# A change to a kernel

A Trainium2 kernel in raw Bass. Each change is traced through the code before it is run; then its result is given, and at the end why.

## The inputs

From the reference program:

~~~python
D_MODEL = 1024
BATCH = 1
SEQ = 128
DEPTH = 2
DEC_BATCH = 1
DEC_SEQ = 256
PAST_LEN = 128
GRID_W = 64
HA = 4
DHA = 64
A_W = HA * 2 * DHA
POOL_WINDOWS = (2, 4, 8, 16)
POOL_G = 4
POOL_GC = 128
POOL_W = POOL_G * POOL_GC
HC = 8
KVC = 2
REPC = HC // KVC
DHC = 64
WINDOW = 128
C_W = HC * DHC
N_BRANCH = 3
BRANCH_W = 512
QBLK = 128
SPLITS = (A_W, A_W, A_W, POOL_W, C_W, KVC * DHC, KVC * DHC)
IN_W = sum(SPLITS)
ROPE_BASE = 10000.0
ROT_HALF = 32
D_FF = 2816
N_EXP = 8
TOP_K = 2
D_FF_E = 1408
N_DENSE = (DEPTH + 1) // 2
N_MOE = DEPTH // 2
EPS = 1e-6
NEG_INF = -1e30
kernel_name = "hybrid_diffusion_prefix_step"
F32 = jnp.float32
_drawn_inputs = setup_inputs
def setup_inputs(seed: int = 0) -> dict:
    key = jax.random.key(seed)
    ks = iter(jax.random.split(key, 40))
    def nrm(shape, scale=1.0):
        return jax.random.normal(next(ks), shape, F32) * scale
    def gain(shape):
        return 1.0 + nrm(shape, 0.05)
    D = D_MODEL
    return {
        "x_prompt": nrm((BATCH, SEQ, D)),
        "x_sample": nrm((DEC_BATCH, DEC_SEQ, D)),
        "cache_diff_k": nrm((DEC_BATCH, DEPTH, PAST_LEN, HA, 2, DHA)),
        "cache_diff_v": nrm((DEC_BATCH, DEPTH, PAST_LEN, HA, 2 * DHA)),
        "cache_win_k": nrm((DEC_BATCH, DEPTH, PAST_LEN, KVC, DHC)),
        "cache_win_v": nrm((DEC_BATCH, DEPTH, PAST_LEN, KVC, DHC)),
        "c": nrm((DEC_BATCH, D)),
        "c_ctx": nrm((D,)),
        "w_ada": nrm((DEPTH, D, 6 * D), 0.5 * D ** -0.5),
        "b_ada": nrm((DEPTH, 6 * D), 0.01),
        "norm1_g": gain((DEPTH, D)),
        "norm2_g": gain((DEPTH, D)),
        "w_in": nrm((DEPTH, D, IN_W), D ** -0.5),
        "w_gate": nrm((DEPTH, D, N_BRANCH * D), D ** -0.5),
        "lam_p": nrm((DEPTH, 4, DHA), 0.1),
        "subln_g": gain((DEPTH, 2 * DHA)),
        "w_pool": nrm((DEPTH, POOL_G, POOL_GC, POOL_GC), POOL_GC ** -0.5),
        "pool_scale": gain((DEPTH, POOL_W)),
        "sink": nrm((DEPTH, HC), 0.5),
        "w_branch": nrm((DEPTH, N_BRANCH, BRANCH_W, D), BRANCH_W ** -0.5),
        "w_out": nrm((DEPTH, D, D), D ** -0.5),
        "w_ff_gate": nrm((N_DENSE, D, D_FF), D ** -0.5),
        "w_ff_up": nrm((N_DENSE, D, D_FF), D ** -0.5),
        "w_ff_down": nrm((N_DENSE, D_FF, D), D_FF ** -0.5),
        "w_router": nrm((N_MOE, D, N_EXP), D ** -0.5),
        "w_ex_gate": nrm((N_MOE, N_EXP, D, D_FF_E), D ** -0.5),
        "w_ex_up": nrm((N_MOE, N_EXP, D, D_FF_E), D ** -0.5),
        "w_ex_down": nrm((N_MOE, N_EXP, D_FF_E, D), D_FF_E ** -0.5),
        "final_g": gain((D,)),
    }
def setup_inputs(seed=0):
    import zlib
    import numpy as np
    out = dict(_drawn_inputs(seed))
    spreads = {}
    factors = {'cache_win_k': 3.122,
     'cache_win_v': 3.073,
     'b_ada': 2.898,
     'subln_g': 4.454,
     'pool_scale': 4.079,
     'sink': 22.681,
     'norm2_g': 2.674}
    for name, (base, spread) in spreads.items():
        noise = np.random.default_rng([zlib.crc32(name.encode()), seed]).standard_normal(out[name].shape)
        drawn = base * np.exp(spread * noise) if base else spread * noise
        out[name] = __import__('jax').numpy.asarray(drawn.astype(out[name].dtype))
    for name, factor in factors.items():
        out[name] = (out[name] * factor).astype(out[name].dtype)
    return out
~~~

## The kernel

This version passes the check below. Parts that the changes do not touch are left out, as marked.

~~~python
import math
from contextlib import ExitStack
import numpy as np
import concourse.bass as bass
from concourse import mybir
F32 = mybir.dt.float32
F32R = mybir.dt.float32r
ALU = mybir.AluOpType
ACT = mybir.ActivationFunctionType
X = mybir.AxisListType.X
P = 128
D = 1024
KD = D // P
DEPTH = 2
BLK = 3
T = BLK * P
GRID_W = 64
HA, DHA = 4, 64
HC, KVC, DHC = 8, 2, 64
# ... lines 20 to 23 left out
IN_W = 3 * A_COLS + 512 + HC * DHC + 2 * KVC * DHC
# ... lines 25 to 32 left out
N_WIN = IN_W // 256
# ... lines 34 to 39 left out
CHUNKS = (512, 512, 384)
# ... lines 41 to 49 left out
assert ADA_AT[-1] == DEPTH * N_ADA // 2 and ADA_AT[4] % RING == 0 == sum(ADA_SLOTS[4:]) % RING
UNITS_AT = [ADA_AT[4] + N_MIX, ADA_AT[6] + 2 * N_MIX + N_HALF * UNIT]
BASE = (ADA_AT[2], UNITS_AT[0] + N_HALF * UNIT)
EARLY = ADA_SLOTS[0] - RING
ADA_STEPS = {2: tuple(range(10)), 3: tuple(range(10)), 4: (1, 3, 5, 7, 9, 10), 5: (1, 3, 5, 7, 9)}
# ... lines 55 to 64 stand in the diff
    ident = np.eye(P, dtype=np.float32)
    pool = np.zeros((P, 4, T + 2 * P), np.float32)
    def mean_minus_self(n, w):
        m = np.zeros((n, n), np.float32)
        for t in range(n):
            lo, hi = max(t - w // 2, 0), min(t + w - w // 2, n)
            m[lo:hi, t] = np.float32(1.0) / np.float32(hi - lo)
# ... lines 72 to 91 left out
    before = (q[:, None] < q[None, :]).astype(np.float32)
    slots = np.broadcast_to(np.arange(P, dtype=np.float32), (P, P))
# ... lines 94 to 100 left out
def prefix_step_kernel(nc, a, outs, const):
    y_prompt, y_sample, new_dk, new_dv, new_wk, new_wv = outs
    ctx = ExitStack()
    with ctx:
        top = [(nc.sbuf_base + 31) // 32 * 32]
        sb_end = nc.sbuf_base + nc.sbuf_bytes_remaining
        def at(name, cols, offset, dt=F32, shape=None):
            return nc.alloc_sbuf_tensor_at(name, [P] + list(shape or [cols]), dt, offset=offset)
        def place(name, shape, dt=F32):
            n = int(np.prod(shape)) * 4
            t = nc.alloc_sbuf_tensor_at(name, [P] + list(shape), dt, offset=top[0])
            top[0] += (n + 31) // 32 * 32
            return t
        def sem(name):
            return ctx.enter_context(nc.semaphore(name))
# ... lines 116 to 123 left out
        hhi = place("hhi", [KD, T], F32R)
        hlo_at = top[0]
        hlo = place("hlo", [KD, T], F32R)
# ... lines 127 to 130 left out
        oraw_at = top[0]
# ... lines 132 to 167 left out
        vtok = place("vtok", [BLK, 640])
        utok_at = top[0]
        utok = place("utok", [BLK, 512])
        qTA = place("qTA", [4, T])
# ... lines 172 to 178 stand in the diff
        pooled = at("pooled", 4 * T, utok_at, shape=[4, T])
        ebuf = at("ebuf", 4 * T, utok_at, shape=[2, 2, T])
        osq = at("osq", 4 * T, gbuf_at, shape=[4, T])
        ctxk = at("ctxk", 768, gbuf_at, shape=[768])
        kcd = at("kcd", 768, gbuf_at + 3072, shape=[BLK, 256])
        vrows = at("vrows", 2 * P, gbuf_at, shape=[DEPTH, P])
        lamrow = at("lamrow", 512, gbuf_at + 1024, shape=[DEPTH * 2, 2, DHA])
        lamprod = at("lamprod", 256, gbuf_at + 3072, shape=[DEPTH * 2, DHA])
# ... lines 187 to 210 left out
        NQ = MAX_TASKS + 2
        owner = at("owner", NQ * N_EXP, gbuf_at + 1536, shape=[NQ, N_EXP])
        by_task = at("by_task", BLK * NQ * N_EXP, gbuf_at + 1536 + 4 * NQ * N_EXP, shape=[BLK, NQ, N_EXP])
# ... lines 214 to 216 left out
        tk = at("tk", 6 * NQ, tk_at, shape=[6, NQ])
        rowx_at = tk_at + (24 * NQ + 31) // 32 * 32
        rowx = at("rowx", 2 * BLK * N_EXP, rowx_at, shape=[2, BLK, N_EXP])
        assert rowx_at + 8 * BLK * N_EXP <= oraw_at
# ... lines 221 to 227 stand in the diff
        mask = cst[:, C_MASK:C_ROPE].rearrange("p (i k) -> p i k", i=2)
        rope = cst[:, C_ROPE:C_TRI].rearrange("p (b c i) -> p b c i", b=2, c=2)
        tri = cst[:, C_TRI:C_POOL]
        ps = ctx.enter_context(nc.psum_tensor("ps", [P, 8, 512], F32))
# ... lines 232 to 234 left out
        hi_done, lo_done, mm_done = sem("hi_done"), sem("lo_done"), sem("mm_done")
# ... lines 236 to 242 left out
        sil_zeroed, silc_ready, pick_ready = sem("sil_zeroed"), sem("silc_ready"), sem("pick_ready")
        sqs_done, mod_done = sem("sqs_done"), sem("mod_done")
# ... lines 245 to 250 stand in the diff
        s_done, nmax_done, e_done, p_done = sem("s_done"), sem("nmax_done"), sem("e_done"), sem("p_done")
        tp_done, pt_evac, pv_done, o_evac = sem("tp_done"), sem("pt_evac"), sem("pv_done"), sem("o_evac")
# ... lines 253 to 281 left out
        def gate_slot(l, o, half, j):
            return BASE[l] + N_WIN + 6 * o + 3 * half + j + sum(ADA_SLOTS[2 * l + 2:2 * l + 2 + min(o, 2)])
# ... lines 284 to 294 left out
        def win_slot(l, s):
            return BASE[l] + s - (l == 0 and s < 3)
# ... lines 297 to 299 left out
        def ada_raw(n):
            if n < RING or n >= ADA_SLOTS[0]:
                return raw[:, n % RING, :]
            n -= RING
# ... lines 304 to 320 stand in the diff
            else:
                eng.wait_ge(raw_in[n % RING], more + 32 * raw_turn(n))
        block = ctx.enter_context(nc.Block())
        @block.sync
        def _(sp):
            def halves(n, dst, src, axis_cols=None):
                prior = n - RING if n >= ADA_SLOTS[0] + RING else n % RING if n >= ADA_SLOTS[0] else -1
                if prior in of_ada:
                    sp.wait_ge(mm_done, prior + 1)
                elif prior >= 0:
                    sp.wait_ge(lo_done, split_count(prior + 1))
                for i in range(2):
                    sp.dma_start(dst[i], src[i]).then_inc(early_in[n - RING] if RING <= n < ADA_SLOTS[0] else
                                                          raw_in[n % RING], 16)
            def k_by_cols(n, w, k, c0, width):
# ... lines 336 to 341 stand in the diff
                    d = raw[:, j, :].rearrange("p (w k c) -> p w k c", w=2, k=KD)
# ... lines 343 to 349 left out
                for dst, src in pieces:
                    sp.dma_start(dst, src).then_inc(raw_in[j], 16)
            def modulation(phase):
                for i in range(ADA_SLOTS[phase]):
                    l, c = divmod(ADA_AT[phase] + i, N_ADA // 2)
                    k_by_cols(ada_slot(phase, i), a["w_ada"][l], KD, 256 * c, 256)
# ... lines 356 to 359 left out
            for l in range(DEPTH):
# ... lines 361 to 367 stand in the diff
                    for half in range(2):
                        for j in range(2):
                            k_by_cols(gate_slot(l, o, half, j), a["w_gate"][l], KD,
                                      br * D + 512 * half + 256 * j, 256)
                        k_by_cols(branch_slot(l, o, half), a["w_branch"][l, br], 4, 512 * half, 512)
                for j in range(4):
                    k_by_cols(out_slot(l, j), a["w_out"][l], KD, 256 * j, 256)
                if l == 0:
                    n0 = UNITS_AT[l]
                    with sp.Fori(0, N_HALF) as u:
# ... lines 378 to 380 left out
                        for s in range(UNIT):
                            sp.wait_ge(lo_done, u * UNIT + split_count(n0 + s - RING + 1))
# ... lines 383 to 388 left out
            def expert_slot(w, s):
                j = s % MRAW
                if s < E_GU:
                    c, which, kh = s // 4, s % 4 // 2, s % 2
                    d = mraw[j][:, 0:E_USED[s]].rearrange("p (k c) -> p k c", k=4)
                    src = w[which][:, 4 * kh:4 * kh + 4, 512 * c:512 * c + CHUNKS[c]]
                else:
# ... lines 396 to 399 left out
                    src = w[2][:, f[0]:f[-1] + 1, :]
                sp.dma_start(d, src).then_inc(mraw_in[j], 16)
            for s in range(MRAW):
                if s < RING:
                    sp.wait_ge(lo_done, split_count(n0 + s - RING + 1))
                if s == RING:
                    sp.wait_ge(o_ready, 3 * DEPTH)
# ... lines 407 to 409 left out
            with sp.Fori(0, last) as q:
                w, after = [expert(sp.value_load(tasks[0:1, bass.ds(i, 1)], min_val=0, max_val=N_EXP - 1))
                            for i in (q, q + 1)]
                for s in range(MRAW, E_UNIT + MRAW):
                    sp.wait_ge(lo_done, q * E_UNIT + split_count(n0 + s - MRAW + 1))
                    expert_slot(w if s < E_UNIT else after, s % E_UNIT)
            w = expert(sp.value_load(tasks[0:1, bass.ds(last, 1)], min_val=0, max_val=N_EXP - 1))
            for s in range(MRAW, E_UNIT):
                sp.wait_ge(lo_done, last * E_UNIT + split_count(n0 + s - MRAW + 1))
# ... lines 419 to 494 left out
        def _(pe):
            def mm3(out, s, m, first, last, **kw):
                pe.matmul(out, s[0], m[0], start=first, stop=False, **kw)
                pe.matmul(out, s[0], m[1], start=False, stop=False, **kw)
                return pe.matmul(out, s[1], m[0], start=False, stop=last, **kw)
            def slot(n, k):
                return [w[:, n % RING, :].rearrange("p (k c) -> p k c", k=k) for w in (whi, wlo)]
            def ada_product(phase, i):
# ... lines 503 to 509 left out
                mm.then_inc(mm_done, 1)
            def ada_end(phase):
                n = 2 * ADA_SLOTS[phase]
                pe.wait_ge(ada_row, phase + 1)
                for c in range(2):
                    mm = pe.matmul(ps[:, 7, 256 + 32 * c:256 + 32 * c + n], adarow[:, c * P:(c + 1) * P], pick[:, 0:n],
                                   start=True, stop=True)
                mm.then_inc(ada_turned, 1)
# ... lines 518 to 538 left out
            def residual_turned(b):
                if b == 0:
                    pe.wait_ge(res_done, 16)
                for k in range(KD):
                    mm = pe.transpose(ps[:, 2 * b + k // 4, (k % 4) * P:(k % 4 + 1) * P],
# ... lines 544 to 594 stand in the diff
                pe.wait_ge(poolm_in, 16 * (l + 1))
                pe.wait_ge(tr_evac, N_TR * (l + 1))
                for g in range(4):
                    u = [utok[:, b, g * P:(g + 1) * P] for b in range(BLK)]
# ... lines 599 to 683 left out
            def wide(l, n, w, x):
# ... lines 685 to 698 left out
                mm.then_inc(mm_done, 1)
            def branch(l, o):
                for half in range(2):
                    i = 6 * l + 2 * o + half
                    for j in range(2):
                        n = gate_slot(l, o, half, j)
                        pe.wait_ge(lo_done, split_count(n + 1))
# ... lines 706 to 712 stand in the diff
                    n = branch_slot(l, o, half)
                    pe.wait_ge(lo_done, split_count(n + 1))
# ... lines 715 to 719 left out
                    w = slot(n, 4)
# ... lines 721 to 728 left out
                    mm.then_inc(mm_done, 1)
            def out_projection(l):
# ... lines 731 to 733 left out
                for half in range(2):
                    pe.wait_ge(merged_ready, 2 * l + half + 1)
                    for n in first:
                        if half == 0:
                            pe.wait_ge(lo_done, split_count(n + 1))
                        w = slot(n, KD)
                        for j in range(2):
# ... lines 741 to 743 left out
                            if half:
                                mm.then_inc((half_done, mm_done)[j], 1)
                for j in range(2, 4):
                    n = out_slot(l, j)
                    if l == 1 and j == 2:
                        pe.wait_ge(merge_done, 6 * DEPTH)
# ... lines 750 to 752 left out
                    pe.wait_ge(lo_done, split_count(n + 1))
# ... lines 754 to 931 left out
        def _(act):
            copy = ACT.Copy
            def hi(n):
                if n in of_ada:
                    return
                raw_wait(act, n)
                if n >= RING:
                    act.wait_ge(mm_done, n - RING + 1)
                act.activation(whi[:, n % RING, :], raw[:, n % RING, :], copy).then_inc(hi_done, 1)
            def ada_rows(phase):
                act.wait_ge(mm_done, ada_slot(phase, ADA_SLOTS[phase] - 1) + 1)
                act.activation(adarow[:, :], ps[:, 7, 0:256], copy).then_inc(ada_row, 1)
            def ada_end(phase):
                a0, a1 = ADA_AT[phase], ADA_AT[phase + 1]
                dst = turned[:, :, :, :].rearrange("p l n v -> p (l n v)")[:, 4 * a0:4 * a1]
                act.wait_ge(ada_turned, phase + 1)
                act.activation(dst.rearrange("p (i c v) -> p c i v", c=2, v=2),
                               ps[:, 7, 256:320].rearrange("p (c i v) -> p c i v", c=2, v=2)[:, :, 0:a1 - a0, :], copy
                               ).then_inc(ada_read, 1)
            def square(m0, m1):
                act.activation(macc[:, m0:m1, :], xT[:, m0:m1, :], ACT.Square).then_inc(sq_done, 1)
            def root(i):
                act.wait_ge(ssq_done, i + 1)
                act.activation(rcol[:, 0, :], ps[:, 4:4 + BLK, 0], ACT.Sqrt, scale=1.0 / D, bias=epsc[:, 0:1]).then_inc(rms_done, 1)
            def residual_turned(b):
                act.wait_ge(x2_tr, b + 1)
                act.activation(xtok2[:, b, :], ps[:, 2 * b:2 * b + 2, :].rearrange("p a c -> p (a c)"), copy).then_inc(x2_ev, 1)
            def modulate(i):
                l, which = i // 2, i % 2
                sh = (SH1, SH2)[which]
                for p in range(4):
# ... lines 963 to 967 left out
                    for v, t in ((0, slice(P, T)), (1, slice(0, P))):
                        act.activation(macc[:, k, t], macc[:, k, t], ACT.Identity,
                                       scale=amul[:, l, which, k, v:v + 1],
# ... lines 971 to 973 left out
                    if i < 3:
# ... lines 975 to 1022 stand in the diff
                act.activation(pooled[:, :, :], ps[:, 4:8, 0:T], copy).then_inc(pool_ev, 1)
            def pool_out(l):
                act.wait_ge(pooly_mm, l + 1)
                for g in range(4):
                    x = act.activation(oraw[:, g, :], ps[:, 4 + g, 0:T], copy, scale=cols[:, l, R_PS + g:R_PS + g + 1])
                    x.then_inc(chain_p, 1)
                act.wait_ge(chain_p, 4 * (l + 1))
                act.activation(ohi[:, :, :], oraw[:, :, :], copy).then_inc(oh_done, 1)
            def attention(l, kind):
# ... lines 1032 to 1043 left out
                def pt_copy(i):
# ... lines 1045 to 1049 left out
                    act.activation(pt[:, n % 2, 0:nk], ps[:, 4 + n % 2, 0:nk], copy).then_inc(pt_evac, 1)
                def o_copy(h):
# ... lines 1052 to 1058 stand in the diff
                exps(0)
                for t in range(12):
                    if t + 1 < 12:
                        exps(t + 1)
                    if t >= 10 and kind == 0:
                        hi(gate_slot(l, kind + 1, 0, t - 10))
# ... lines 1065 to 1075 left out
                if kind == 0:
                    act.activation(osq[:, :, :], oraw[:, :, :], ACT.Square).then_inc(osq_done, 1)
                    act.wait_ge(oss_done, l + 1)
                    act.activation(osq[:, 3, :], ps[:, 4, 0:T], ACT.Sqrt, scale=1.0 / P, bias=epsc[:, 0:1]).then_inc(orms_done, 1)
                else:
                    o_high(l, kind)
            def o_high(l, kind):
                if kind == 0:
                    act.wait_ge(on_done, l + 1)
                act.wait_ge(mm_done, branch_slot(l, kind, 1) + 1)
                act.activation(ohi[:, :, :], oraw[:, :, :], copy).then_inc(oh_done, 1)
            def gate_out(l, o, half, j):
                n = gate_slot(l, o, half, j)
                act.wait_ge(mm_done, n + 1)
# ... lines 1090 to 1092 left out
                act.activation(gbuf[:, 2 * j:2 * j + 2, :], pair(gate_pair(l, n)), ACT.Tanh, scale=0.5).then_inc(gate_evac, 1)
            def units():
                n0 = UNITS_AT[0]
                with act.Fori(0, N_HALF) as u:
                    def unit_hi(s):
                        act.wait_ge(raw_in[s % RING], u * (32 * UNIT // RING) + 32 * raw_turn(n0 + s))
                        act.wait_ge(mm_done, u * UNIT + (n0 + s - RING + 1))
                        used = len(DOWN[s - GU]) * D if GU <= s < UNIT else SLOT
                        act.activation(whi[:, s % RING, 0:used], raw[:, s % RING, 0:used], copy).then_inc(hi_done, 1)
                    for s in range(UNIT):
                        unit_hi(s + 2)
                        if s < GU:
                            act.wait_ge(mm_done, u * UNIT + (n0 + s + 1))
# ... lines 1106 to 1122 left out
            def expert_task(q, more):
# ... lines 1124 to 1141 left out
                act.activation(ysb[:, 0:512], ps[:, 4, :], copy).then_inc(ya_ev, 1)
            def experts():
                act.activation(fin[:, 1, 0:1], epsc[:, :], copy).then_inc(ya_ev, 1)
# ... lines 1145 to 1160 left out
            for r, src in ((R_BADA, a["b_ada"]), (R_N1, a["norm1_g"]), (R_N2, a["norm2_g"]), (R_PS, a["pool_scale"]),
                           (R_SUB, a["subln_g"])):
                n = src.shape[1] // P
                act.dma_start(vrows[r:r + n, :, :], src.rearrange("l (r c) -> r l c", c=P)).then_inc(init_in, 16)
            for r, src in ((R_C, a["c"][0]), (R_CTX, a["c_ctx"]), (R_FIN, a["final_g"])):
                n = src.shape[0] // P
                act.dma_start(vrows[r:r + n, 0, :], src.rearrange("(r c) -> r c", c=P)).then_inc(init_in, 16)
# ... lines 1168 to 1174 left out
            act.activation(cols[:, 0, :], ps[:, 6, 0:R_END], copy).then_inc(v_ev, 1)
            act.activation(cols[:, 1, 0:R_C], ps[:, 6, P:P + R_C], copy).then_inc(v_ev, 1)
# ... lines 1177 to 1182 left out
            for b in range(BLK):
                act.wait_ge(x_tr, b + 1)
                act.activation(xT[:, :, b * P:(b + 1) * P],
                               ps[:, 2 * b:2 * b + 2, :].rearrange("p a (k t) -> p (a k) t", t=P), copy).then_inc(x_ev, 1)
# ... lines 1187 to 1191 left out
            ada_end(0)
            hi(win_slot(0, 0))
            act.wait_ge(mods_ready, 1)
            for l in range(DEPTH):
                b0 = BASE[l]
# ... lines 1197 to 1214 stand in the diff
                    if o:
                        attention(l, o - 1)
                    for half in range(2):
                        for j in range(2):
                            n = gate_slot(l, o, half, j)
                            hi(n + 2)
# ... lines 1221 to 1226 left out
                for half in range(2):
                    k = slice(4 * half, 4 * half + 4)
                    act.wait_ge(mm_done, gate_slot(l, 2, 1, 1) + 1)
                    act.wait_ge(merge_done, 6 * l + 5 + half)
                    act.activation(hhi[:, k, :], macc[:, k, :], copy, scale=0.5).then_inc(mh_done, 1)
                for j in range(4):
                    if l == 1 and j == 2:
                        act.wait_ge(g2_tr, 1)
                        act.activation(adarow[0:KD, :], ps[0:KD, 7, 0:2 * P], copy).then_inc(g2_ready, 1)
# ... lines 1236 to 1249 left out
                else:
                    act.wait_ge(rt_rows, 1)
                    act.activation(lrow[:, :], ps[:, 7, 0:T], copy).then_inc(lrow_ready, 1)
                    for b in range(BLK):
                        act.wait_ge(h2_tr, b + 1)
                        act.activation(h2tok[:, b, :], ps[:, 2 * b:2 * b + 2, :].rearrange("p a c -> p (a c)"), copy
                                       ).then_inc(h2_ev, 1)
# ... lines 1257 to 1263 stand in the diff
            def link(ins):
                count[0] += 1
                ins.then_inc(chain_v, 1)
                dve.wait_ge(chain_v, count[0])
            def lo(n):
                if n in of_ada:
                    return
                dve.wait_ge(hi_done, split_count(n + 1))
                dve.tensor_tensor(wlo[:, n % RING, :], raw[:, n % RING, :], whi[:, n % RING, :].bitcast(F32),
                                  ALU.subtract).then_inc(lo_done, 1)
# ... lines 1274 to 1295 left out
            def h_low(i, p):
                k = slice(2 * p, 2 * p + 2)
                dve.wait_ge(hf_done, 4 * i + p + 1)
                dve.tensor_tensor(hlo[:, k, :], macc[:, k, :], hhi[:, k, :].bitcast(F32), ALU.subtract).then_inc(h_ready, 1)
# ... lines 1300 to 1310 left out
            def modulations(l, c0, c1, norms, read):
                dve.wait_ge(ada_read, read)
                b = cols[:, l, R_BADA + c0:R_BADA + c1].unsqueeze(2).to_broadcast([P, c1 - c0, 2])
                m = mods[:, l, c0:c1]
                link(dve.tensor_tensor(m, turned[:, l, c0:c1, :], b, ALU.add))
# ... lines 1316 to 1318 left out
                    link(dve.tensor_tensor(amul[:, l, which], amul[:, l, which],
                                           cols[:, l, g:g + KD].unsqueeze(2).to_broadcast([P, KD, 2]), ALU.mult))
# ... lines 1321 to 1331 stand in the diff
                              for i in range(2))
                    a1, a2 = x[:, :, :, 0, :], x[:, :, :, 1, :]
                    dve.tensor_tensor(t1, a2, si, ALU.mult)
                    link(dve.tensor_tensor(t2, a1, si, ALU.mult))
                    dve.tensor_tensor(a1, a1, co, ALU.mult)
# ... lines 1337 to 1349 stand in the diff
                            if g == 1 and i == 1:
                                x.then_inc(rope_done, 1)
# ... lines 1352 to 1399 left out
            def merge(l, o, half):
                dve.wait_ge(mm_done, branch_slot(l, o, half) + 1)
                dve.wait_ge(gate_evac, 12 * l + 4 * o + 2 * half + 2)
                dst = macc[:, 4 * half:4 * half + 4, :]
                if o == 0:
                    dve.scalar_tensor_tensor(dst, gbuf[:, :, :], 1.0, ps[:, 4:8, 0:T], ALU.add, ALU.mult).then_inc(merge_done, 1)
# ... lines 1406 to 1426 left out
            def router():
# ... lines 1428 to 1459 left out
                index = slotc[:, P:P + NQ].unsqueeze(2).to_broadcast([P, NQ, 8])
# ... lines 1461 to 1576 left out
            def units():
                n0 = UNITS_AT[0]
                with dve.Fori(0, N_HALF) as u:
# ... lines 1580 to 1595 left out
                    for m in range(KD):
                        if m < KD - 1:
                            dve.wait_ge(down_m, u * (KD - 1) + (m + 1))
                        else:
                            dve.wait_ge(mm_done, u * UNIT + (n0 + UNIT))
# ... lines 1601 to 1613 left out
            dve.memset(rope_t[:, :, :], 0.0).then_inc(unit_done, 8)
# ... lines 1615 to 1619 left out
            dve.tensor_reduce(pick[:, :], ident.rearrange("p (j v) -> p v j", v=32), X, ALU.add).then_inc(pick_ready, 1)
# ... lines 1621 to 1628 left out
            dve.wait_ge(lam_done, DEPTH)
# ... lines 1630 to 1636 left out
            lo(win_slot(0, 0))
            for l in range(DEPTH):
                b0 = BASE[l]
# ... lines 1640 to 1649 stand in the diff
                    if o == 2:
                        o_low(l, o)
                    for half in range(2):
                        for j in range(2):
                            lo(gate_slot(l, o, half, j) + 2)
# ... lines 1655 to 1690 left out
def kernel(**inputs):
# ... lines 1692 to 1702 left out
    outs = [nc.dram_tensor(f"out_{i}_dram", s, F32, kind="ExternalOutput").ap() for i, s in enumerate(_OUTS)]
# ... lines 1704 to 1706 left out
~~~

## The check

Each version is built for the chip and then run in the instruction-level simulator with its race detector on. The run must end, and the outputs must be finite and agree with the reference within bounds. A version can fail by a data race, a semaphore race, a deadlock, NaN or inf, wrong values, a read of memory that it has not written, or a refusal by the build. The simulator fills memory that was never written with NaN and refuses most reads of bytes that still belong to an earlier tile.

## Change 1, to the kernel above

~~~diff
--- before.py
+++ after.py
@@ -55,10 +55,12 @@
 assert all(2 + len(ADA_STEPS[p]) == ADA_SLOTS[p] <= 16 for p in ADA_STEPS)
 SQS = (1, 2, 2 + N_HALF, 3 + N_HALF)
 SQ0 = (0, 5, 5 + 5 * N_HALF, 10 + 5 * N_HALF)
-WIN = (0, 1, 2, 3, 8, 9, 10, 4, 5, 6, 7)
-N_ROT = 7
-WIN_INC = N_WIN + 1
-N_TR = N_ROT + 1
+PROJ = ((0, 512), (512, 512), (2048, 512), (2560, 256), (1024, 512), (1536, 512))
+Q_A, K_A, Q_C, KV_C, V_A, U_B = range(len(PROJ))
+PROJ_SLOTS = ((0, 1), (2, 3), (4, 5), (6,), (7, 8), (9, 10))
+N_ROT = 4
+WIN_INC = 3 * len(PROJ) - 1
+N_TR = 8
 R_BADA, R_N1, R_N2, R_PS, R_SUB, R_C, R_CTX, R_FIN, R_END = 0, 48, 56, 64, 68, 69, 77, 85, 93
 SH1, SC1, G1, SH2, SC2, G2 = (8 * i for i in range(6))
 def shape_constants():
@@ -172,7 +174,7 @@
         kTA = place("kTA", [4, 512])
         qTC = place("qTC", [4, T])
         kTC = place("kTC", [2, 512])
-        stage = place("stage", [2, BLK, 256])
+        stage = place("stage", [BLK, 512])
         ctxv = place("ctxv", [640])
         assert top[0] <= sb_end, (top[0], sb_end)
         pt = at("pt", 2 * T, stage_off := top[0] - 2560 - 2 * BLK * 256 * 4, shape=[2, T])
@@ -221,7 +223,7 @@
         assert 5632 + 8 * KF * P <= 3 * 4 * 4 * T and 4 * SLOT * (MRAW - RING) + 12 * D <= top[0] - shared
         ssum = at("ssum", 2 * T, olo_at, shape=[2, T])
         rcmp = at("rcmp", 2 * BLK * 64, gbuf_at, shape=[2, BLK, 64])
-        rope_t = at("rope_t", 256, oraw_at, shape=[2, 128])
+        rope_t = at("rope_t", 512, oraw_at, shape=[2, 256])
         assert top[0] <= sb_end, (top[0], sb_end)
         assert shared + 2 * KF * T * 4 + 6144 <= sb_end
         ident = cst[:, 0:P]
@@ -245,6 +247,7 @@
         sq_done, ssq_done, xn_done, hf_done = sem("sq_done"), sem("ssq_done"), sem("xn_done"), sem("hf_done")
         h_ready = sem("h_ready")
         win_evac, rope_done, tr_done, tr_evac = sem("win_evac"), sem("rope_done"), sem("tr_done"), sem("tr_evac")
+        proj_block = sem("proj_block")
         layer_in = [sem(f"layer_in{l}") for l in range(DEPTH)]
         poolm_in, kv_out = sem("poolm_in"), sem("kv_out")
         pool_mm, pool_ev, pooly_mm = sem("pool_mm"), sem("pool_ev"), sem("pooly_mm")
@@ -304,17 +307,18 @@
             return early_hi[:, n, :] if n < RING else early_lo[:, n - RING, :]
         def split_count(n):
             return n - sum(x < n for x in of_ada)
-        def win_turn(l, i):
-            return WIN_INC * l + i + 1 + (i >= 6)
+        def evac_turn(l, u, b):
+            return WIN_INC * l + 3 * u + b + 1 - (u > KV_C)
+        def block_turn(l, u, b):
+            return 2 * (len(PROJ) - 1) * l + 2 * (u - (u > KV_C)) + b + 1
         def gate_pair(l, n):
-            return (n - gate_slot(l, 0, 0, 0) + 1) % 2
-        def win_out(s, b=None):
-            if s < 2:
-                out = ps[:, 3 * s:3 * s + 3, 0:256]
-            else:
-                out = ps[:, 2 * (s % 2):2 * (s % 2) + 2, :].rearrange("p a c -> p (a c)")[:, 0:BLK * 256].rearrange(
-                    "p (b c) -> p b c", b=BLK)
-            return out if b is None else out[:, b, :]
+            return (n - gate_slot(l, 0, 0, 0)) % 2
+        def proj_out(u):
+            return ps[:, 3 * (u % 2):3 * (u % 2) + 3, 0:PROJ[u][1]]
+        def turned_banks(ti):
+            if ti % 2 == 0:
+                return (0, 1) if ti in (0, 4) else (3, 4)
+            return (2, 6) if ti in (1, 5) else (5, 6)
         def raw_wait(eng, n, more=0):
             if RING <= n < ADA_SLOTS[0]:
                 eng.wait_ge(early_in[n - RING], 32)
@@ -336,6 +340,13 @@
                 d = ada_raw(n)[:, 0:k * width].rearrange("p (k c) -> p k c", k=k)
                 s = w.rearrange("(k p) c -> p k c", p=P)[:, :, c0:c0 + width]
                 halves(n, [d[:, 0:k // 2], d[:, k // 2:k]], [s[:, 0:k // 2], s[:, k // 2:k]])
+            def projection_slot(l, s):
+                u = [s in x for x in PROJ_SLOTS].index(True)
+                c0, width = PROJ[u]
+                if u == KV_C:
+                    k_by_cols(win_slot(l, s), a["w_in"][l], KD, c0, width)
+                else:
+                    k_by_cols(win_slot(l, s), a["w_in"][l, 512 * PROJ_SLOTS[u].index(s):][0:512], 4, c0, width)
             def unit_slot(w, s):
                 j = s % RING
                 if s < GU:
@@ -361,7 +372,7 @@
                 for s in range(N_WIN):
                     if l == 0 and s == 3:
                         modulation(1)
-                    k_by_cols(win_slot(l, s), a["w_in"][l], KD, 256 * WIN[s], 256)
+                    projection_slot(l, s)
                 for o, br in enumerate(ORDER):
                     if o:
                         modulation(2 * l + o + 1)
@@ -544,51 +555,62 @@
                                       xT[:, k, b * P:(b + 1) * P], ident)
                 mm.then_inc(x2_tr, 1)
             def rot_transposes(l, ti):
-                r = N_TR * l + ti
-                pe.wait_ge(rope_done, N_ROT * l + ti + 1)
-                if r >= 1:
-                    pe.wait_ge(tr_evac, r)
-                for c in range(2):
+                pe.wait_ge(rope_done, N_ROT * l + ti // 2 + 1)
+                if ti % 2 and (l or ti > 1):
+                    pe.wait_ge(tr_evac, N_TR * l + ti - 1)
+                for c, bank in enumerate(turned_banks(ti)):
                     for b in range(BLK):
-                        src = kcd[:, b, c * P:(c + 1) * P] if ti == 6 else stage[:, ti % 2, b, c * P:(c + 1) * P]
-                        mm = pe.transpose(ps[:, 4 + c, b * P:(b + 1) * P], src, ident)
+                        x = 256 * (ti % 2) + c * P
+                        src = kcd[:, b, c * P:(c + 1) * P] if ti == 6 else stage[:, b, x:x + P]
+                        mm = pe.transpose(ps[:, bank, b * P:(b + 1) * P], src, ident)
                 mm.then_inc(tr_done, 1)
             def input_projection(l):
-                def window(s, ks):
-                    n = win_slot(l, s)
-                    w = slot(n, KD)
-                    for b in range(BLK):
-                        for k in ks:
-                            mm = mm3(win_out(s, b), [h[:, k, b * P:(b + 1) * P] for h in (hhi, hlo)],
-                                     [x[:, k, :] for x in w], k == 0, k == KD - 1)
-                    if KD - 1 in ks:
-                        mm.then_inc(mm_done, 1)
+                def products(u, b, ks):
+                    s = PROJ_SLOTS[u][ks[0] // 4 if len(PROJ_SLOTS[u]) == 2 else 0]
+                    w = slot(win_slot(l, s), 4 if len(PROJ_SLOTS[u]) == 2 else KD)
+                    for k in ks:
+                        kw = k % 4 if len(PROJ_SLOTS[u]) == 2 else k
+                        mm = mm3(proj_out(u)[:, b, :], [h[:, k, b * P:(b + 1) * P] for h in (hhi, hlo)],
+                                 [x[:, kw, :] for x in w], k == 0, k == KD - 1)
+                    return mm
                 for p in range(4):
                     pe.wait_ge(h_ready, 8 * l + p + 1)
-                    for s in range(2):
-                        if p == 0:
-                            pe.wait_ge(lo_done, split_count(win_slot(l, s) + 1))
-                        window(s, (2 * p, 2 * p + 1))
-                for s in range(2, N_WIN):
-                    pe.wait_ge(lo_done, split_count(win_slot(l, s) + 1))
-                    pe.wait_ge(win_evac, win_turn(l, s - 2))
-                    window(s, range(KD))
-                    if s == 2:
-                        pe.wait_ge(win_evac, WIN_INC * l + 2)
-                        rot_transposes(l, 0)
-                        if l == 0:
+                    if p % 2 == 0:
+                        pe.wait_ge(lo_done, split_count(win_slot(l, p // 2) + 1))
+                    for b in range(BLK):
+                        mm = products(Q_A, b, (2 * p, 2 * p + 1))
+                        if p == 3 and b < 2:
+                            mm.then_inc(proj_block, 1)
+                    if p % 2:
+                        mm.then_inc(mm_done, 1)
+                for u in range(1, len(PROJ)):
+                    if u > 1:
+                        pe.wait_ge(win_evac, evac_turn(l, u - 2, 2) if u - 2 != KV_C else evac_turn(l, KV_C, 1))
+                        pe.wait_ge(tr_evac, N_TR * l + (2 * (u - 1) if u < U_B else N_TR))
+                    for i, s in enumerate(PROJ_SLOTS[u]):
+                        pe.wait_ge(lo_done, split_count(win_slot(l, s) + 1))
+                        for b in range(BLK):
+                            mm = products(u, b, range(4 * i, 4 * i + 4) if u != KV_C else range(KD))
+                            if b == BLK - 1:
+                                mm.then_inc(mm_done, 1)
+                            elif i == 1:
+                                mm.then_inc(proj_block, 1)
+                            if i == 0 and b and u <= V_A:
+                                ti = 2 * (u - 1) + b - 1
+                                if ti < N_TR - 1:
+                                    rot_transposes(l, ti)
+                                else:
+                                    context_transposes(l)
+                        if l == 0 and s == 2:
                             ada_product(1, 0)
-                    if s == 3 and l == 0:
-                        ada_end(1)
-                    if s <= N_ROT:
-                        rot_transposes(l, s - 1)
-                    if s == N_ROT + 2:
-                        context_transposes(l)
+                        if l == 0 and s == 3:
+                            ada_end(1)
             def context_transposes(l):
                 pe.wait_ge(layer_in[l], 16 * 8)
-                pe.wait_ge(tr_evac, N_TR * l + 7)
+                pe.wait_ge(tr_evac, N_TR * l + 6)
                 for c in range(6):
-                    mm = pe.transpose(ps[:, 4 + c // 4, (c % 4) * P:(c % 4 + 1) * P], ctxk[:, c * P:(c + 1) * P], ident)
+                    mm = pe.transpose(ps[:, turned_banks(7)[c // 4], (c % 4) * P:(c % 4 + 1) * P],
+                                      ctxk[:, c * P:(c + 1) * P], ident)
                 mm.then_inc(tr_done, 1)
             def pool_sums(l):
                 pe.wait_ge(win_evac, WIN_INC * (l + 1))
@@ -706,7 +728,7 @@
                         if i and j == 0:
                             pe.wait_ge(gate_evac, 2 * i)
                         if o == half == 0:
-                            pe.wait_ge(win_evac, win_turn(l, 9 + j))
+                            pe.wait_ge(win_evac, evac_turn(l, V_A, 2) if j == 0 else evac_turn(l, U_B, 0))
                         if o and half == 0 and j == 0:
                             pe.wait_ge(e_done, 24 * l + 12 * o)
                         wide(l, n, slot(n, KD), (hhi, hlo))
@@ -975,48 +997,54 @@
                         act.activation(hhi[:, k:k + 2, :], macc[:, k:k + 2, :], copy).then_inc(hf_done, 1)
                     if i == p == 0:
                         hi(win_slot(0, 1))
-            def input_evac(l, i):
-                act.wait_ge(mm_done, win_slot(l, i) + 1)
-                src, s = win_out(i), WIN[i]
-                if i < N_ROT:
-                    if i >= 2:
-                        act.wait_ge(tr_done, N_TR * l + i - 1)
-                    if i == 4:
-                        act.wait_ge(kv_out, 16 * (6 * l + 2))
-                    if i == 0 and l:
-                        act.wait_ge(kv_out, 16 * 6 * l)
-                    act.activation(stage[:, i % 2], src, copy).then_inc(win_evac, 1)
-                    if s == 10:
-                        act.activation(vtok[:, :, 512:640], src[:, :, P:256], copy).then_inc(win_evac, 1)
-                elif s < 6:
-                    act.activation(vtok[:, :, (s - 4) * 256:(s - 3) * 256], src, copy).then_inc(win_evac, 1)
-                else:
-                    act.activation(utok[:, :, (s - 6) * 256:(s - 5) * 256], src, copy).then_inc(win_evac, 1)
-                if s in (2, 3, 4, 5, 10):
-                    act.wait_ge(win_evac, win_turn(l, i))
-                if s in (2, 3):
-                    act.dma_start(new_dk[0, l].rearrange("t h m d -> t (h m d)")[:, (s - 2) * 256:(s - 1) * 256],
-                                  stage[:, i % 2, 0, :]).then_inc(kv_out, 16)
-                if s in (4, 5):
-                    act.dma_start(new_dv[0, l].rearrange("t h e -> t (h e)")[:, (s - 4) * 256:(s - 3) * 256],
-                                  vtok[:, 0, (s - 4) * 256:(s - 3) * 256]).then_inc(kv_out, 16)
-                if s == 10:
-                    act.dma_start(new_wk[0, l].rearrange("t g d -> t (g d)"), stage[:, 0, 0, 0:P]).then_inc(kv_out, 16)
+            def input_evac(l, u):
+                out = proj_out(u)
+                if u <= KV_C and u:
+                    act.wait_ge(tr_done, N_TR * l + 2 * u)
+                if u == Q_A and l:
+                    act.wait_ge(kv_out, 16 * 4 * l)
+                if u == Q_C:
+                    act.wait_ge(kv_out, 16 * (4 * l + 1))
+                for b in range(BLK):
+                    if u == KV_C or b == BLK - 1:
+                        act.wait_ge(mm_done, win_slot(l, PROJ_SLOTS[u][-1]) + 1)
+                    else:
+                        act.wait_ge(proj_block, block_turn(l, u, b))
+                    if u == KV_C:
+                        act.activation(stage[:, :, 0:P], out[:, :, 0:P], copy).then_inc(win_evac, 1)
+                        act.activation(vtok[:, :, 512:640], out[:, :, P:256], copy).then_inc(win_evac, 1)
+                        break
+                    dst = vtok[:, b, 0:512] if u == V_A else utok[:, b, :] if u == U_B else stage[:, b, :]
+                    act.activation(dst, out[:, b, :], copy).then_inc(win_evac, 1)
+                if u == K_A:
+                    act.wait_ge(win_evac, evac_turn(l, K_A, 0))
+                    act.dma_start(new_dk[0, l].rearrange("t h m d -> t (h m d)"), stage[:, 0, :]).then_inc(kv_out, 16)
+                if u == KV_C:
+                    act.wait_ge(win_evac, evac_turn(l, KV_C, 1))
+                    act.dma_start(new_wk[0, l].rearrange("t g d -> t (g d)"), stage[:, 0, 0:P]).then_inc(kv_out, 16)
                     act.dma_start(new_wv[0, l].rearrange("t g d -> t (g d)"), vtok[:, 0, 512:640]).then_inc(kv_out, 16)
+                if u == V_A:
+                    act.wait_ge(win_evac, evac_turn(l, V_A, 0))
+                    act.dma_start(new_dv[0, l].rearrange("t h e -> t (h e)"), vtok[:, 0, 0:512]).then_inc(kv_out, 16)
             def turned_evac(l, ti):
                 act.wait_ge(tr_done, N_TR * l + ti + 1)
-                src = ps[:, 4:6, 0:T]
-                if ti < 2:
-                    act.activation(qTA[:, 2 * ti:2 * ti + 2, :], src, copy, scale=DHA ** -0.5).then_inc(tr_evac, 1)
+                b0, b1 = turned_banks(ti)
+                src = ps[:, b0:b0 + 2, 0:T]
+                if b1 > b0 + 1:
+                    dst, scale = (qTA, DHA ** -0.5) if ti == 1 else (qTC, DHC ** -0.5)
+                    act.activation(dst[:, 2, :], ps[:, b0, 0:T], copy, scale=scale)
+                    act.activation(dst[:, 3, :], ps[:, b1, 0:T], copy, scale=scale).then_inc(tr_evac, 1)
+                elif ti == 0:
+                    act.activation(qTA[:, 0:2, :], src, copy, scale=DHA ** -0.5).then_inc(tr_evac, 1)
                 elif ti < 4:
                     act.activation(kTA[:, 2 * ti - 4:2 * ti - 2, 0:T], src, copy).then_inc(tr_evac, 1)
                 elif ti < 6:
-                    act.activation(qTC[:, 2 * ti - 8:2 * ti - 6, :], src, copy, scale=DHC ** -0.5).then_inc(tr_evac, 1)
+                    act.activation(qTC[:, 0:2, :], src, copy, scale=DHC ** -0.5).then_inc(tr_evac, 1)
                 elif ti == 6:
                     act.activation(kTC[:, :, 0:T], src, copy).then_inc(tr_evac, 1)
                 else:
-                    act.activation(kTA[:, :, T:512], ps[:, 4, :].rearrange("p (h c) -> p h c", h=4), copy)
-                    act.activation(kTC[:, :, T:512], ps[:, 5, 0:256].rearrange("p (h c) -> p h c", h=2),
+                    act.activation(kTA[:, :, T:512], ps[:, b0, :].rearrange("p (h c) -> p h c", h=4), copy)
+                    act.activation(kTC[:, :, T:512], ps[:, b1, 0:256].rearrange("p (h c) -> p h c", h=2),
                                    copy).then_inc(tr_evac, 1)
             def pool_copy(l):
                 act.wait_ge(pool_mm, l + 1)
@@ -1052,7 +1080,7 @@
                     act.wait_ge(pv_done, it0 + 3 * per * (h + 1))
                     act.activation(oraw[:, h, :], ps[:, 6, 0:T], copy).then_inc(o_evac, 1)
                 if kind == 0:
-                    act.wait_ge(kv_out, 16 * 6 * (l + 1))
+                    act.wait_ge(kv_out, 16 * 4 * (l + 1))
                     act.wait_ge(o_ready, 3 * l + 1)
                 else:
                     act.wait_ge(o_ready, 3 * l + 2)
@@ -1197,18 +1225,23 @@
                 if l:
                     root(2 * l)
                 modulate(2 * l)
-                for s in range(N_WIN):
-                    hi(win_slot(l, s + 2))
-                    input_evac(l, s)
-                    if s == 2:
-                        turned_evac(l, 0)
-                    if 2 <= s <= N_ROT:
-                        turned_evac(l, s - 1)
-                    if s == N_ROT + 2:
-                        turned_evac(l, 7)
-                    if l == 0 and s == 2:
+                for u, slots in enumerate(PROJ_SLOTS):
+                    late = l == 0 and u == K_A
+                    if not late:
+                        hi(win_slot(l, slots[0] + 2))
+                    if 1 <= u <= V_A:
+                        for ti in (2 * u - 2, 2 * u - 1):
+                            turned_evac(l, ti)
+                    if late:
+                        hi(win_slot(l, slots[0] + 2))
                         ada_rows(1)
-                    if l == 0 and s == 3:
+                    if l == 0 and u == Q_A:
+                        input_evac(l, u)
+                    if len(slots) == 2:
+                        hi(win_slot(l, slots[1] + 2))
+                    if l or u:
+                        input_evac(l, u)
+                    if late:
                         ada_end(1)
                 pool_copy(l)
                 for o in range(3):
@@ -1257,7 +1290,7 @@
                     act.wait_ge(h2_ev, BLK)
                     act.dma_start(h2d.rearrange("(b p) d -> p b d", p=P), h2tok[:, :, :]).then_inc(h2_out, 16)
                     experts()
-            act.wait_ge(kv_out, 16 * 6 * DEPTH)
+            act.wait_ge(kv_out, 16 * 4 * DEPTH)
         @block.vector
         def _(dve):
             count = [0]
@@ -1321,11 +1354,11 @@
                 if 0 in norms:
                     lam_init = 0.8 - 0.6 * math.exp(-0.3 * l)
                     link(dve.tensor_scalar(subg[:, l:l + 1], cols[:, l, R_SUB:R_SUB + 1], 1.0 - lam_init, None, ALU.mult))
-            def rotate(l, ti):
-                dve.wait_ge(win_evac, win_turn(l, ti))
-                heads = 2 if ti == 6 else 4
+            def rotate(l, u):
+                heads = 2 if u == KV_C else 8
                 for b in range(2):
-                    x = stage[:, ti % 2, b + 1, 0:heads * 64].rearrange("p (h s f i) -> p h s f i", h=heads, s=2, f=2)
+                    dve.wait_ge(win_evac, evac_turn(l, u, 1 if u == KV_C else b + 1))
+                    x = stage[:, b + 1, 0:heads * 64].rearrange("p (h s f i) -> p h s f i", h=heads, s=2, f=2)
                     co, si = (rope[:, b, c, :].rearrange("p (s i) -> p s i", s=2).unsqueeze(1)
                               .to_broadcast([P, heads, 2, 16]) for c in range(2))
                     t1, t2 = (rope_t[:, i, 0:heads * 32].rearrange("p (h s i) -> p h s i", h=heads, s=2)
@@ -1337,13 +1370,13 @@
                     link(dve.tensor_tensor(a2, a2, co, ALU.mult))
                     dve.tensor_tensor(a1, a1, t1, ALU.subtract)
                     x = dve.tensor_tensor(a2, a2, t2, ALU.add)
-                    if b == 0 or ti == 6:
+                    if b == 0 or u == KV_C:
                         link(x)
                     else:
                         x.then_inc(rope_done, 1)
-                        dve.wait_ge(rope_done, N_ROT * l + ti + 1)
-                if ti == 6:
-                    src = stage[:, ti % 2, :, 0:P]
+                        dve.wait_ge(rope_done, N_ROT * l + u + 1)
+                if u == KV_C:
+                    src = stage[:, :, 0:P]
                     for g in range(2):
                         for i in range(2):
                             x = dve.tensor_copy(kcd[:, :, g * P + i * 64:g * P + i * 64 + 64], src[:, :, g * 64:g * 64 + 64])
@@ -1640,10 +1673,14 @@
                 if l:
                     reciprocal_root(2 * l)
                 normalise(2 * l, l > 0)
-                for s in range(N_WIN):
-                    lo(win_slot(l, s + 2))
-                    if s < N_ROT:
-                        rotate(l, s)
+                for u, slots in enumerate(PROJ_SLOTS):
+                    lo(win_slot(l, slots[0] + 2))
+                    if l == 0 and u == Q_A:
+                        rotate(l, u)
+                    if len(slots) == 2:
+                        lo(win_slot(l, slots[1] + 2))
+                    if u < N_ROT and (l or u):
+                        rotate(l, u)
                 for o in range(3):
                     if o:
                         attention(l, o - 1)
~~~

### Trace

1. Hunks in order.
   - Constants: `PROJ`, `PROJ_SLOTS`; `N_ROT` 7 to 4, `WIN_INC` to 17, `N_TR` 8.
   - `stage` becomes [3, 512]; `rope_t` doubles to 512 words.
   - New semaphore `proj_block`.
   - Helpers `evac_turn`, `block_turn`, `proj_out`, `turned_banks`; `gate_pair` parity flips.
   - Sync: `projection_slot` loads four k-tiles by 512 columns, or eight by 256.
   - PE: transposes, projection, context transposes, and the first-gate wait.
   - ACT: `input_evac`, `turned_evac`, `kv_out` counts, layer loop.
   - DVE: `rotate` works per unit, with a new loop order.

2. Are the weights the right ones? The column starts 0, 512, 2048, 2560, 1024, 1536 with their widths cover 2816 = `IN_W`. For slot 3, `PROJ_SLOTS[1].index(3)` is 1, so rows 512 to 1023 and columns 512 to 1023 are loaded, 4*512 = 2048 words, the same as 8*256. On PE, `ks[0] // 4` picks the slot and `k % 4` the tile. For Q_A, p = 0,1 use slot 0 and p = 2,3 use slot 1, with `lo_done` awaited at p = 0 and p = 2. The operands agree.

3. Are the accumulation groups sound? Each block b has its own bank, `3*(u%2)+b`. `k == 0` starts it and `k == KD - 1` stops it. A 512-word fp32 output fills exactly one 2 KiB bank. The Trainium skill's PSUM page says a starting matmul clears bits over its whole bank; here no other open group lies in that bank. Sound.

4. Do the counts match? `proj_block`: two increments for each of Q_A, K_A, Q_C, V_A, U_B, 10 per layer. `block_turn(0,4,0)` = 2*3+1 = 7, and six precede it. `win_evac`: 3+3+3+2+3+3 = 17; `evac_turn(0,3,1)` = 11, `evac_turn(0,4,0)` = 12, `evac_turn(0,5,2)` = 17. `rope_done`: four per layer, ti = 6 waits for 4. `kv_out`: dk, wk, wv, dv, so 4 per layer; the Q_C wait of 16*(4l+1) comes when only dk is new, because layer 1's Q_A waited for all 64. `mm_done` still gets one per slot: slot 2, the ada product, slot 3, in that order.

5. Are banks reused safely? Unit 1 writes 3 to 5 during ti = 0 into (0,1) and ti = 1 into (2,6). Banks 0 to 2 were read by the evacuations of Q_A; `rope_done` 1 follows DVE's wait for `win_evac` 3, so those reads are over. Unit 2 into 0 to 2 waits `tr_evac` 2. Then ti = 2 uses (3,4) after `rope_done` 2, and ti = 3 uses (5,6) after `tr_evac` 2, which freed bank 6. Unit 3 waits `tr_evac` 4 and `win_evac` 6. Unit 4 waits `tr_evac` 6; ti = 6 uses (3,4) behind `rope_done` 4, which implies `win_evac` 11, so bank 5 is free for context as well, and `tr_evac` 6 frees bank 6. Unit 5 waits `tr_evac` 8. Every pair is ordered.

6. Is bank 6 busy at the first ti = 1, which has no `tr_evac` wait at l = 0? In the printed lines it held `ps[:, 6, 0:R_END]` and column sums at `ps[:, 4:4 + BLK, 0]`. ACT reads both before the normalised data lets `h_ready` rise, and PE has passed `h_ready` 4. At l = 1 the root reads bank 6 before `h_ready` likewise. Closed for these two.

7. Does evacuation of ti land correctly? ti = 1 and 5 split banks 2 and 6 into heads 2 and 3 of qTA and qTC; ti = 0 and 4 go to heads 0:2; ti = 2, 3 to kTA 0:2 and 2:4; 6 to kTC; 7 reads 5 and 6. Only the second of the split copies increments `tr_evac`; the skill's PSUM page makes ScalarE's queue strict FIFO, and the increment sits on the later copy. The destinations are right.

8. Can stage be overwritten early? K_A's copies wait `tr_done` 2, Q_C's wait 4 plus the dk DMA, KV_C's wait 6. `rotate` writes blocks 1 and 2 of `stage` only, so the DMAs of block 0 do not meet its writes. DVE waits `win_evac` for its own block before each half. The KV branch waits for increment 11 and copies to `kcd` after `link(x)`. No opening.

9. Does l = 0 deadlock? ACT: hi(2), evac Q_A, hi(3), turned 0 and 1, hi(4), `ada_rows(1)`, hi(5), evac K_A, `ada_end(1)`. PE: slot 2 with ti = 0, 1, ada product, slot 3, `ada_end(1)`. DVE: lo(2), rotate Q_A, lo(3), lo(4), lo(5), rotate K_A. ti = 0 needs rotate Q_A, which needs only the Q_A evacuation, placed before hi(3). hi(4) needs an earlier slot's `mm_done`, incremented before ti = 1. PE's `ada_row` wait is met by `ada_rows(1)`, ahead of the K_A evacuation. No cycle.

10. Middle and last trips. u = 2: hi(6), turned 2 and 3, hi(7), evac Q_C; PE needs lo(4) and lo(5), both already issued. u = 3: hi(8), turned 4 and 5, evac KV. u = 4: hi(9), turned 6 and 7, hi(10). u = 5: hi(11), hi(12), the first two gate slots; the gate loop continues at n+2. DVE repeats that order and rotates only after the matching lo. In layer 1, hi(3) before evac Q_A needs only earlier products. It runs on.

11. Does the flipped `gate_pair` conflict? The old first gate waited on windows 9 then 10, in banks 2,3 then 0,1, so pair i is banks 2i, 2i+1. Now j = 0 takes 0,1 behind `evac_turn(l, V_A, 2)`, and j = 1 takes 2,3 behind that and `evac_turn(l, U_B, 0)`, which is bank 3. Later halves wait `gate_evac` 2*i, and each new branch waits `e_done`. The attention's own waits for these banks are left out.

12. Does `rope_t` fit? Eight heads need 8*32 = 256 words per row, which it has, and `memset` covers it. It occupies 2048 bytes at `oraw_at`; oraw has 4*T words, 6144 bytes. Other tenants at that address are left out. The `stage` total stays 1536 words, so `pt` keeps its place.

13. Weighing: no fault shows in the printed lines. The riskiest new access is ti = 3 writing bank 6 after ti = 1, closed by `pe.wait_ge(tr_evac, N_TR * l + ti - 1)`. What remains is the hidden use of gate banks and of `oraw_at`. The forecast is a run that ends with matching outputs.

Verdict before the run: it passes the check (chance of passing: 82 in 100).

### Result

The version passed the check. It also gave the right result on a Trainium2 chip.

## Why change 1 passed

A near version failed with a data race:

~~~text
PsumBankConflict: PSUM bank conflict (core 0): PE WRITE(ps) and the earlier Activation READ(ps) both use PSUM bank 3, partitions 0-31, and nothing orders them: the earlier instruction is Activation instruction #66 and engine PE is only synchronized with Activation instructions through #65.
Prior Instruction I-7437 : ACT Activation out=[dt.float32@vtok_93_set+512:[[1920, 128], [640, 3], [1, 128]]] in=[dt.float32@ps_set+1664:[[4096, 128], [512, 3], [1, 128]], 0, 1, 0] func=ActivationFunctionType.Copy  update:S[win_evac]++1
[cut]
~~~

From that version to this one:

~~~diff
--- before.py
+++ after.py
@@ -1030,11 +1030,15 @@
                 act.wait_ge(tr_done, N_TR * l + ti + 1)
                 b0, b1 = turned_banks(ti)
-                src = ps[:, b0:b1 + 1:b1 - b0, 0:T]
-                if ti < 2:
-                    act.activation(qTA[:, 2 * ti:2 * ti + 2, :], src, copy, scale=DHA ** -0.5).then_inc(tr_evac, 1)
+                src = ps[:, b0:b0 + 2, 0:T]
+                if b1 > b0 + 1:
+                    dst, scale = (qTA, DHA ** -0.5) if ti == 1 else (qTC, DHC ** -0.5)
+                    act.activation(dst[:, 2, :], ps[:, b0, 0:T], copy, scale=scale)
+                    act.activation(dst[:, 3, :], ps[:, b1, 0:T], copy, scale=scale).then_inc(tr_evac, 1)
+                elif ti == 0:
+                    act.activation(qTA[:, 0:2, :], src, copy, scale=DHA ** -0.5).then_inc(tr_evac, 1)
                 elif ti < 4:
                     act.activation(kTA[:, 2 * ti - 4:2 * ti - 2, 0:T], src, copy).then_inc(tr_evac, 1)
                 elif ti < 6:
-                    act.activation(qTC[:, 2 * ti - 8:2 * ti - 6, :], src, copy, scale=DHC ** -0.5).then_inc(tr_evac, 1)
+                    act.activation(qTC[:, 0:2, :], src, copy, scale=DHC ** -0.5).then_inc(tr_evac, 1)
                 elif ti == 6:
                     act.activation(kTC[:, :, 0:T], src, copy).then_inc(tr_evac, 1)
@@ -1354,5 +1358,5 @@
                 heads = 2 if u == KV_C else 8
                 for b in range(2):
-                    dve.wait_ge(win_evac, evac_turn(l, u, 0 if u == KV_C else b + 1))
+                    dve.wait_ge(win_evac, evac_turn(l, u, 1 if u == KV_C else b + 1))
                     x = stage[:, b + 1, 0:heads * 64].rearrange("p (h s f i) -> p h s f i", h=heads, s=2, f=2)
                     co, si = (rope[:, b, c, :].rearrange("p (s i) -> p s i", s=2).unsqueeze(1)
~~~

The likeliest break was the KV unit. `proj_out(KV_C)` lies in banks 3 to 5. ACT evacuates it with two activations, each incrementing `win_evac`: the `stage` copy (increment 10 in layer 0) and the `vtok` copy (11). Transpose `ti == 6` then writes banks 3 and 4, and on PE only `pe.wait_ge(rope_done, N_ROT * l + ti // 2 + 1)` orders it after those reads. In the passing version DVE first waits `evac_turn(l, u, 1 if u == KV_C else b + 1)`, which is 11, so `rope_done` 4 carries both reads.

The near version had 0 there and waited only for 10. Its message names ACT's read at `ps_set+1664` = 3*512 + 128, written to `vtok` from column 512: the second copy, in bank 3, while PE knew ACT only through #65. The PE instruction is not named in what is printed; it is likely the first `ti == 6` transpose. The message's rule goes by bank and partitions, and the Trainium skill's PSUM page agrees: disjoint columns of one bank and quadrant still collide. The change to `turned_evac` does not bear on this message.

The trace in hindsight. The forecast was right. Step 5 decided it: "`rope_done` 4, which implies `win_evac` 11", with step 8 reading the same wait; recounted, both hold.

No printed line makes a step false. Step 13 ranks `ti` = 3 in bank 6 as riskiest; the near version broke at bank 3 instead, though step 5 had closed it.

Step 9's "incremented before ti = 1" for hi(4) rests on `RING`, whose value is left out; but the printed assert makes it divide `sum(ADA_SLOTS[4:])`, which is 8 + 7 = 15, so it is not 2, and if the ring has more than one slot it is 3 or more; from 3 up the slot counted back is slot 2 or an earlier one, so the step holds. ACT also runs `turned_evac` before hi(4), so no cycle follows. Steps 11 and 12 rested on left-out users of the gate banks and `oraw_at`; the pass settles those doubts for this run, and the chip gave the right result.

To carry over. When one unit is evacuated by two reads of the same PSUM banks, and a later TensorE write is ordered only through another engine's semaphore, check that this engine waited for an increment that covers the last read (its own, or that of a later compute instruction or drain of the reading engine), even when columns differ.
